# A change to a kernel

A Trainium2 kernel in Tile. Each change is traced through the code before it is run; then its result is given, and at the end why.

## The inputs

From the reference program:

~~~python
D_MODEL = 1024
BATCH = 1
SEQ = 256
DEPTH = 1
CHUNK = 64
GMLP_BLOCK = 128
GMLP_GROUPS = 4
GMLP_WIDTH = D_MODEL
GMLP_GROUP_DIM = GMLP_WIDTH // GMLP_GROUPS
SB_HEADS = 16
SB_HEAD_DIM = 64
SB_WIDTH = SB_HEADS * SB_HEAD_DIM
SB_QBLOCK = 128
D_FF = 2816
N_BRANCHES = 2
D_IN = 2 * GMLP_WIDTH + 3 * SB_WIDTH + N_BRANCHES * D_MODEL
EPS = 1e-6
DEPTH_2 = 2
N_HEADS = 16
HEAD_DIM = D_MODEL // N_HEADS
D_FF_2 = 4 * D_MODEL
N_A_LAYERS = DEPTH_2 // 2
N_B_LAYERS = DEPTH_2 - N_A_LAYERS
MOBA_BLOCK = 256
MOBA_TOPK = 3
MOBA_Q_CHUNK = 16
FOX_Q_BLOCK = 128
RMS_EPS = 1e-6
NEG_INF = -1e30
_drawn_inputs = setup_inputs
def setup_inputs(seed=0):
    out = dict(first_inputs(seed))
    for name, value in second_inputs(seed + 1).items():
        if name != "x":
            out[name + "_2"] = value
    return out
def setup_inputs(seed=0):
    import zlib
    import numpy as np
    out = dict(_drawn_inputs(seed))
    spreads = {}
    factors = {'b_gate': 5.164,
     'gmlp_ln_g': 4.17,
     'gmlp_ln_b': 3.738,
     'ff2_norm': 2.975,
     'attn_norm_2': 8.0,
     'kv_norm_2': 8.0,
     'mlp_norm_2': 3.553,
     'final_norm_2': 2.854}
    for name, (base, spread) in spreads.items():
        noise = np.random.default_rng([zlib.crc32(name.encode()), seed]).standard_normal(out[name].shape)
        drawn = base * np.exp(spread * noise) if base else spread * noise
        out[name] = __import__('jax').numpy.asarray(drawn.astype(out[name].dtype))
    for name, factor in factors.items():
        out[name] = (out[name] * factor).astype(out[name].dtype)
    return out
~~~

## The kernel

This version passes the check below. Parts that the changes do not touch are left out, as marked.

~~~python
from contextlib import ExitStack
import concourse.bass as bass
import concourse.tile as tile
from concourse import mybir
from concourse._compat import with_exitstack
F32 = mybir.dt.float32
F32R = mybir.dt.float32r
BF = mybir.dt.bfloat16
I32 = mybir.dt.int32
AF = mybir.ActivationFunctionType
OP = mybir.AluOpType
AX = mybir.AxisListType
D = 1024
T = 256
DFF = 2816
DFF2 = 4096
EPS = 1e-6
NEG = -1e30
RAW = 6
HI = 5
LO = 4
class Group:
    def __init__(self, ring, srcs, ktiles, xin, tok=False, stagger=0, wide=False):
        self.ring, self.srcs, self.ktiles, self.xin = ring, srcs, ktiles, xin
        self.tok, self.stagger, self.wide = tok, stagger, wide
        self.width = sum(c for _, _, c in srcs)
        self.banks = self.width // (128 if wide else 256)
        self.kph = 1024 // self.width
        self.ps = None
# ... lines 30 to 38 left out
):
    nc = tc.nc
    V, S, PE = nc.vector, nc.scalar, nc.tensor
    consts = ctx.enter_context(tc.tile_pool(name="consts", bufs=1))
    raws = ctx.enter_context(tc.tile_pool(name="raws", bufs=RAW))
    whis = ctx.enter_context(tc.tile_pool(name="whis", bufs=HI))
    wlos = ctx.enter_context(tc.tile_pool(name="wlos", bufs=LO))
    big = ctx.enter_context(tc.tile_pool(name="big", bufs=1))
    tmps = ctx.enter_context(tc.tile_pool(name="tmps", bufs=9))
    smalls = ctx.enter_context(tc.tile_pool(name="smalls", bufs=4))
    psum = ctx.enter_context(tc.tile_pool(name="psum", bufs=4, space=bass.MemoryType.PSUM))
    ctx.enter_context(tc.manual_schedule())
    def slot(i, shape, dt=F32, name="slot"):
        return big.tile(shape, dt, name=f"{name}{i}", tag=f"s{i}")
    def temp(dt=F32, name="tmp"):
        return tmps.tile([128, 768], dt, name=name, tag="tmp")
    def bank(ring):
        return psum.tile([128, 512], F32, name=f"ps{ring}", tag=f"ps{ring}")
    def flip(ring):
        return {"A": "B", "B": "A"}[ring]
    def both(ap):
        return ap.rearrange("p a t -> p (a t)")
    def raw32(ap):
        return ap.bitcast(F32)
    def v2(ap):
        return ap.rearrange("p (a b) -> p a b", a=2)
    def bc2(ap):
        return ap[:, None, :].to_broadcast([128, 2, T])
    halves, units, events, before, between = [], [], {}, {}, {}
    def at(u, fn, *a):
        events.setdefault(int(u), []).append((fn, a))
    def pre(u, fn, *a):
        before.setdefault(int(u), []).append((fn, a))
    def mid(u, fn, *a):
        between.setdefault(int(u), []).append((fn, a))
    def add(g):
        g.u0 = len(units)
        hs = []
        for k0 in range(0, g.ktiles, g.kph):
            hs.append(len(halves))
            halves.append((g, k0))
        n = len(hs) - g.stagger
        units.extend((g, [h]) for h in hs[:n])
        if g.stagger:
            units.append((g, hs[n:]))
        g.u1 = len(units) - 1
        return g
    raw_t, hi_t, lo_t = {}, {}, {}
    state = {"hi": 0, "lo": 0, "dma": 0}
    def issue_dma():
        h = state["dma"]
        if h >= len(halves):
            return
        state["dma"] += 1
        g, k0 = halves[h]
        t = raws.tile([128, g.kph, g.width], F32, name="raw", tag="raw")
        raw_t[h] = t
        off = 0
        for ap, c0, cols in g.srcs:
            ld = ap.shape[1]
            nc.sync.dma_start(
                t[:, :, off:off + cols],
                bass.AP(tensor=ap.tensor, offset=ap.offset + k0 * 128 * ld + c0,
                        ap=[[ld, 128], [128 * ld, g.kph], [1, cols]]))
            off += cols
    def split_hi(n):
        while state["hi"] <= min(n, len(halves) - 1):
            h = state["hi"]
            state["hi"] += 1
            hi_t[h] = whis.tile([128, 1024], F32R, name="whi", tag="whi")
            S.activation(hi_t[h], raw_t[h].rearrange("p k c -> p (k c)"), AF.Copy)
    def split_lo(n):
        while state["lo"] <= min(n, len(halves) - 1):
            h = state["lo"]
            state["lo"] += 1
            lo_t[h] = wlos.tile([128, 1024], F32R, name="wlo", tag="wlo")
            V.tensor_sub(lo_t[h], raw_t.pop(h).rearrange("p k c -> p (k c)"), raw32(hi_t[h]))
            issue_dma()
    def unit_mm(u):
        g, hs = units[u]
        if g.ps is None:
            g.ps = [bank(g.ring) for _ in range(g.banks)]
            g.started = [False] * g.banks
        seq = [(h, kl) for h in hs for kl in range(g.kph)]
        def mm(b, dst, lhsT, rhs, stop):
            PE.matmul(dst, lhsT, rhs, start=not g.started[b], stop=stop, skip_group_check=True)
            g.started[b] = True
        def ws(h, kl, b, parts=(0, 1, 2)):
            k = halves[h][1] + kl
            last = k == g.ktiles - 1
            if g.wide:
                col = kl * g.width + b * 128
                wh, wl = hi_t[h][:, col:col + 128], lo_t[h][:, col:col + 128]
                x = g.xin(k, b)
                if len(parts) == 3:
                    mm(b, g.ps[b][:, :T], wl, x[:, 0, :], False)
                    mm(b, g.ps[b], wh, both(x), last)
                for i in parts if len(parts) == 1 else ():
                    mm(b, g.ps[b][:, T:] if i == 1 else g.ps[b][:, :T], wl if i == 2 else wh,
                       x[:, int(i == 1), :], False)
                return
            for j in range(2):
                nt = 2 * b + j
                col = kl * g.width + nt * 128
                wh, wl = hi_t[h][:, col:col + 128], lo_t[h][:, col:col + 128]
                x = g.xin(k, nt)
                dst = g.ps[b][:, j * T:(j + 1) * T]
                for i in parts:
                    mm(b, dst, wl if i == 2 else wh, x[:, int(i == 1), :], last and j == 1 and i == 2)
        def tsm(h, kl, tok, chs):
            k = halves[h][1] + kl
            last = k == g.ktiles - 1
            nch = g.width // 512
            xh, xl = (g.xin(k, 0)[:, i, tok * 128:(tok + 1) * 128] for i in range(2))
            for ch in chs:
                col = kl * g.width + ch * 512
                b = tok * nch + ch
                mm(b, g.ps[b], xh, hi_t[h][:, col:col + 512], False)
                mm(b, g.ps[b], xh, lo_t[h][:, col:col + 512], False)
            for ch in chs:
                col = kl * g.width + ch * 512
                b = tok * nch + ch
                mm(b, g.ps[b], xl, hi_t[h][:, col:col + 512], last)
        if g.tok:
            nch = g.width // 512
            if len(hs) > 1:
                for b in range(g.banks):
                    for h, kl in seq:
                        tsm(h, kl, b // nch, (b % nch,))
            else:
                for h, kl in seq:
                    for tok in range(2):
                        tsm(h, kl, tok, range(nch))
        elif len(hs) > 1:
            for b in range(g.banks):
                for h, kl in seq:
                    ws(h, kl, b)
        elif u < 2:
            for b in range(g.banks):
                for i in range(3):
                    for h, kl in seq:
                        ws(h, kl, b, (i,))
        else:
            for h, kl in seq:
                for b in range(g.banks):
                    ws(h, kl, b)
    gains0 = tmps.tile([128, 768], F32, name="gains0", tag="tmp")
    V.memset(gains0[:, :128], 0.0)
    jp = consts.tile([128, 128], I32)
    nc.gpsimd.iota(jp, pattern=[[1, 128]], base=0, channel_multiplier=-1)
    ident = consts.tile([128, 128], F32)
    V.tensor_scalar(ident, jp, 0.0, None, op0=OP.is_equal)
    x_in = slot(0, [128, 2, D], name="xin")
    gains = consts.tile([128, 128], F32)
    V.memset(gains, 0.0)
    def rows(ap, r, n, dst=gains):
        nc.sync.dma_start(dst[r:r + n, :128], bass.AP(tensor=ap.tensor, offset=ap.offset, ap=[[128, n], [1, 128]]))
    def load_x(c0, cols):
        for t in range(2):
            nc.sync.dma_start(
                x_in[:, t, c0:c0 + cols],
                bass.AP(tensor=x.tensor, offset=x.offset + t * 128 * D + c0, ap=[[D, 128], [1, cols]]))
    load_x(0, 256)
    rows(ff1_norm, 0, 8, gains0)
    G_FF1, G_MIX, G_FF2, G_FIN, G_AT, G_KV, G_MLP, G_BG = 0, 8, 16, 24, 32, 48, 56, 72
    bs_bc = consts.tile([128, 4, 128], F32)
    w_s = consts.tile([128, 4, 128], F32)
    wf_raw = consts.tile([128, 8, 16], F32)
    bf_col = consts.tile([16, 1], F32)
    def load_consts():
        rows(mix_norm, G_MIX, 8)
        rows(ff2_norm, G_FF2, 8)
        rows(final_norm, G_FIN, 8)
        rows(attn_norm_2, G_AT, 16)
        rows(kv_norm_2, G_KV, 8)
        rows(mlp_norm_2, G_MLP, 16)
        rows(b_gate, G_BG, 16)
        for dst, ap, pat in (
                (w_s, gmlp_w_s, [[128, 128], [128 * 128, 4], [1, 128]]),
                (bs_bc, gmlp_b_s, [[0, 128], [128, 4], [1, 128]]),
                (wf_raw, w_f_2, [[16, 128], [128 * 16, 8], [1, 16]]),
                (bf_col, b_f_2, [[1, 16], [1, 1]])):
            nc.sync.dma_start(dst, bass.AP(tensor=ap.tensor, offset=ap.offset, ap=pat))
    gcol = consts.tile([128, 128], F32)
    gfa = consts.tile([128, 8], F32)
    ones = consts.tile([128, 128], F32)
    V.memset(ones, 1.0)
    eps = consts.tile([128, 1], F32)
    V.memset(eps, EPS)
    one = ones[:, 0:1]
    eps2 = consts.tile([128, 1], F32)
    V.memset(eps2, EPS * EPS)
    xT = consts.tile([128, 8, T], F32)
    identb = consts.tile([128, 128], BF)
    maskS = consts.tile([128, 2, 128], BF)
    maskF = consts.tile([128, 256], BF)
    tri = consts.tile([128, 128], F32R)
    nones = consts.tile([128, 128], F32R)
    dist = consts.tile([128, 384], F32)
    maskA = consts.tile([128, 384], F32)
    wmT = consts.tile([128, 4, 128], F32)
    def late_consts():
        V.tensor_copy(identb, ident)
        for j in range(2):
            V.tensor_scalar(maskS[:, j, :], jp, 0.0, NEG, op0=OP.is_le, op1=OP.mult)
            V.tensor_scalar(maskF[:, j * 128:(j + 1) * 128], jp, 0.0, NEG, op0=OP.is_gt, op1=OP.mult)
        V.tensor_scalar(tri, jp, 0.0, -1.0, op0=OP.is_le, op1=OP.mult)
        V.tensor_scalar(nones, ones, -1.0, None, op0=OP.mult)
        V.tensor_scalar(dist[:, 256:384], jp, -1.0, None, op0=OP.mult)
        V.tensor_copy(dist[:, 128:256], dist[:, 256:384])
        V.tensor_scalar(dist[:, 0:128], dist[:, 256:384], 128.0, None, op0=OP.add)
        V.memset(maskA[:, 0:128], 0.0)
        V.tensor_scalar(maskA[:, 128:256], jp, 0.0, NEG, op0=OP.is_gt, op1=OP.mult)
        V.tensor_scalar(maskA[:, 256:384], jp, 0.0, NEG, op0=OP.is_gt, op1=OP.mult)
    def w_s_prep(ring):
        p = bank(ring)
        for g in range(4):
            PE.transpose(p[:, g * 128:(g + 1) * 128], w_s[:, g, :], ident)
        V.tensor_copy(wmT, p.rearrange("p (g t) -> p g t", g=4))
        V.memset(wmT[64:128, :, 0:64], 0.0)
    def hn_tile():
        return [big.tile([128, 8, 2, T], F32R, name="hn", tag="hn")]
    def part(ts, k, i, n=1):
        per = 8 // len(ts) if len(ts) == 1 else 4
        v = ts[k // per][:, k % per:k % per + n, i, :]
        return v if n > 1 else v[:, 0, :]
    def xpair(ts, k):
        per = 8 // len(ts) if len(ts) == 1 else 4
        return ts[k // per][:, k % per]
    def split(hi, lo, src):
        S.activation(hi, src, AF.Copy)
        V.tensor_sub(lo, src, raw32(hi))
    def second(g, p, name="gs"):
        t = v2(temp(name=name)[:, :512])
        for j in range(2):
            S.activation(t[:, j, :], g.ps[2 * p + j][:, T:], AF.Copy)
        return t
    def first(g, p, t):
        for j in range(2):
            V.tensor_add(t[:, j, :], g.ps[2 * p + j][:, :T], t[:, j, :])
    def splits(n0, outs, i):
        for k in (n0, n0 + 1):
            for ts, cols in outs:
                if i == 0:
                    S.activation(part(ts, k, 0), xT[:, k, :], AF.Copy, scale=cols[:, k:k + 1])
                else:
                    V.scalar_tensor_tensor(part(ts, k, 1), xT[:, k, :], cols[:, k:k + 1], raw32(part(ts, k, 0)),
                                           op0=OP.mult, op1=OP.subtract)
    def resid(g, b, alpha, outs):
        xb = xT[:, 2 * b:2 * b + 2, :]
        V.scalar_tensor_tensor(xb, v2(g.ps[b]), alpha, xb, op0=OP.mult, op1=OP.add)
        splits(2 * b, outs, 0)
        splits(2 * b, outs, 1)
    def resid_wide(u, g, p, n0, alpha, outs):
        t = second(g, p, "rs")
        xb = xT[:, n0:n0 + 2, :]
        def add_on():
            V.scalar_tensor_tensor(xb, t, alpha, xb, op0=OP.mult, op1=OP.add)
            for j in range(2):
                V.scalar_tensor_tensor(xb[:, j, :], g.ps[2 * p + j][:, :T], alpha, xb[:, j, :],
                                       op0=OP.mult, op1=OP.add)
        pre(u + 1, add_on)
        mid(u + 1, splits, n0, outs, 0)
        pre(u + 2, splits, n0, outs, 1)
    R = {}
    def squares(half, cols=None):
        sq = []
        for b in (2 * half, 2 * half + 1):
            t = temp(name="sq")
            if cols is None:
                S.activation(v2(t[:, :512]), xT[:, 2 * b:2 * b + 2, :], AF.Square)
            else:
                for j in range(2):
                    k = 2 * b + j
                    S.activation(t[:, j * T:(j + 1) * T], xT[:, k, :], AF.Square, scale=cols[:, k:k + 1])
            sq.append(t[:, :512])
        return sq
    def norm_at(u, ring, two=False, cols=False, u0=None, fring=None):
        n = 512 if two else T
        gains_of = (None, gcol[:, G_FIN:G_FIN + 8]) if two else (None,)
        def a0():
            R.clear()
            R["acc"] = smalls.tile([128, 2, T], F32, name="acc", tag="acc", bufs=1)
            R["half"] = []
            for c in gains_of:
                sq = squares(0, c)
                V.tensor_add(sq[0], sq[0], sq[1])
                R["half"].append(sq[0])
        def a1():
            R["sq"] = [squares(1, c) for c in gains_of]
        def b():
            for i, (h, sq) in enumerate(zip(R["half"], R["sq"])):
                V.tensor_add(sq[0], sq[0], sq[1])
                V.tensor_add(h, h, sq[0])
                V.tensor_add(R["acc"][:, i, :], h[:, :T], h[:, T:])
        def c():
            p = bank(ring)
            R["p"] = p
            PE.matmul(p[:, :n], ones, both(R["acc"])[:, :n], start=True, stop=True)
            r = smalls.tile([128, T], F32, name="rstd", tag="rstd", bufs=2)
            S.activation(r, p[:, :T], AF.Sqrt, bias=eps, scale=1.0 / D)
            R["r"] = r
        def d():
            r = R["r"]
            V.reciprocal(r, r)
            if not two:
                e(r)
        def d2():
            r = smalls.tile([128, T], F32, name="rstd2", tag="rstd", bufs=2)
            S.activation(r, R["p"][:, :T], AF.Copy, scale=EPS)
            V.tensor_add(r, r, R["p"][:, T:2 * T])
            S.activation(r, r, AF.Sqrt, bias=eps2, scale=1.0 / D)
            V.reciprocal(r, r)
            e(r)
        def d3(ks):
            for k in ks:
                V.scalar_tensor_tensor(xT[:, k, :], xT[:, k, :], gcol[:, G_FIN + k:G_FIN + k + 1], R["r"],
                                       op0=OP.mult, op1=OP.mult)
        def e(r):
            R["bc"] = r
            if cols:
                rq = smalls.tile([128, T], F32, name="rq", tag="rq", bufs=1)
                V.tensor_scalar(rq, r, 0.125, None, op0=OP.mult)
                R["q"] = rq
        def f():
            r = R["bc"]
            p = bank(fring or ring)
            for t in range(2):
                PE.transpose(p[:, t * 128:(t + 1) * 128], r[:, t * 128:(t + 1) * 128], ident)
            rc = smalls.tile([128, 2], F32, name="rcol", tag="rcol", bufs=2)
            V.tensor_copy(rc, p[:, :T].rearrange("p (t c) -> p t c", t=2)[:, :, 0])
            R["col"] = rc
        pre(u + 1 if u0 is None else u0, a0)
        pre(u + 2, a1)
        mid(u + 2, b)
        v = u + 4 if two else u + 3
        at(v, c)
        if two:
            pre(v + 1, d2)
            pre(v + 4, d)
            for i in range(4):
                pre(v + 5 + i, d3, (2 * i, 2 * i + 1))
        else:
            pre(v + 1, d)
        if cols:
            at(v + 3, f)
    def colsof(base, i=0):
        return gcol[:, base + 8 * i:base + 8 * i + 8]
    A, B = "A", "B"
    cur = {}
    def hn_in(k, nt):
        return xpair(cur["hn"], k)
    def fixed_in(name):
        def f(k, nt):
            ts = cur[name]
            assert (id(ts), k) in ready, (name, k)
            return xpair(ts, k)
        return f
    ready = set()
    def hidden(name, slots):
        def mk():
            cur[name] = [slot(i, [128, 4, 2, T], F32R, name=name) for i in slots]
        return mk
    def put_hidden(u, name, nt, src):
        ts = cur[name]
        def lo():
            V.tensor_sub(part(ts, nt, 1, 2), src, raw32(part(ts, nt, 0, 2)))
            ready.update((id(ts), nt + j) for j in range(2))
        S.activation(part(ts, nt, 0, 2), src, AF.Copy)
        pre(u + 1, lo)
    def ffn(ring, name, wg, wu, wd, slots):
        r, lead = ring, None
        for i in range(DFF // 256):
            g = add(Group(r, [(wg, 256 * i, 256), (wu, 256 * i, 256)], 8, hn_in, wide=True))
            if lead is None:
                lead = g
                at(g.u0, hidden(name, slots))
                norm_at(g.u0, flip(r), u0=None if g.u0 else 2)
            def gate2(g=g):
                g.gate = second(g, 0, "gt")
            def gate1(g=g):
                first(g, 0, g.gate)
                V.tensor_mul(g.gate, g.gate, bc2(R["bc"]))
            def gate0(g=g):
                S.activation(g.gate, g.gate, AF.Silu)
                g.up = second(g, 1, "ut")
            def up1(g=g):
                first(g, 1, g.up)
                V.tensor_mul(g.up, g.up, bc2(R["bc"]))
                V.tensor_mul(g.up, g.up, g.gate)
            def up0(g=g, i=i):
                put_hidden(g.ev + 2, name, 2 * i, g.up)
            g.ev = max(g.u1, lead.u0 + 4)
            at(g.ev, gate2)
            pre(g.ev + 1, gate1)
            mid(g.ev + 1, gate0)
            pre(g.ev + 2, up1)
            mid(g.ev + 2, up0)
            r = flip(r)
        return down(r, wd, DFF // 128, fixed_in(name))
    def down(r, w, ktiles, xin, stagger=2):
        return [add(Group((r, flip(r))[i], [(w, 512 * i, 512)], ktiles, xin, stagger=i * stagger, wide=True))
                for i in range(2)]
    g1, u1, d1 = ff1_w_gate[0], ff1_w_up[0], ff1_w_down[0]
    ff1 = ffn(A, "ffa", g1, u1, d1, (1, 2, 3, 4, 5, 6))
    def resid_to(gs, alpha, bases, second=(8, 2)):
        outs = []
        def mk():
            cur["hn"] = hn_tile()
            outs.append((cur["hn"], bases[0]()))
        def mk2():
            if len(bases) > 1:
                cur["hn2"] = [slot(i, [128, 4, 2, T], F32R, name="kv") for i in second]
                outs.append((cur["hn2"], bases[1]()))
        at(gs[0].u1, mk)
        at(gs[0].u1, mk2)
        for i in range(4):
            if len(gs) > 1:
                g, p = gs[i // 2], i % 2
                u = g.u1 + p * (1 if g.stagger else 2)
                at(u, lambda u=u, g=g, p=p, i=i: resid_wide(u, g, p, 2 * i, alpha, outs))
            else:
                at(gs[0].u1 + i // 2, lambda i=i: resid(gs[0], i, alpha, outs))
    resid_to(ff1, 0.5, [lambda: colsof(G_MIX)])
    win = w_in[0]
    r = flip(ff1[1].ring)
    gates = []
    for i in range(4):
        gates.append(add(Group(r, [(win, 5120 + i * 512, 512)], 8, hn_in, wide=True)))
        r = flip(r)
    norm_at(gates[0].u0, flip(gates[0].ring), cols=True, fring=gates[0].ring)
    at(gates[0].u0 + 1, late_consts)
    at(gates[0].u0 + 1, w_s_prep, flip(gates[0].ring))
    lnp = {}
    def ln_load():
        lnp["t"] = slot(2, [128, 2, D], name="lnp")
        for i, ap in enumerate((gmlp_ln_g, gmlp_ln_b)):
            S.dma_start(lnp["t"][:, i, :], bass.AP(tensor=ap.tensor, offset=ap.offset, ap=[[0, 128], [1, D]]))
    at(gates[0].u0 + 3, ln_load)
    def gate_evac(u, g, q, p):
        i, nt = q // 2, 4 * (q % 2) + 2 * p
        if nt == 0:
            cur["gate", i] = slot((0, 7)[i], [128, 8, T], name="gate")
        t = second(g, p, "gl")
        def g1():
            first(g, p, t)
            V.tensor_mul(t, t, bc2(R["bc"]))
        def g0():
            for j in range(2):
                S.activation(cur["gate", i][:, nt + j, :], t[:, j, :], AF.Sigmoid,
                             bias=gcol[:, G_BG + 8 * i + nt + j:G_BG + 8 * i + nt + j + 1])
        pre(u + 1, g1)
        mid(u + 1, g0)
    for q, g in enumerate(gates):
        for p in range(2):
            u = max(g.u1, gates[0].u0 + 4) + p
            at(u, gate_evac, u, g, q, p)
    gv = add(Group(r, [(win, D, D)], 8, hn_in, tok=True))
    gu = []
    for i in range(2):
        r = flip(r)
        gu.append(add(Group(r, [(win, 512 * i, 512)], 8, hn_in, wide=True)))
    def gv_evac(b):
        if b == 0:
            cur["gv"] = slot(8, [128, 2, D], name="gv")
        t, ch = divmod(b, 2)
        S.activation(cur["gv"][:, t, ch * 512:(ch + 1) * 512], gv.ps[b], AF.Gelu, scale=R["col"][:, t:t + 1])
    def gu_evac(u, b):
        if b == 0:
            cur["u"] = slot(1, [128, 8, T], name="u")
        t = second(gu[b // 2], b % 2, "ul")
        def g1():
            first(gu[b // 2], b % 2, t)
            V.tensor_mul(t, t, bc2(R["bc"]))
        pre(u + 1, g1)
        mid(u + 1, S.activation, cur["u"][:, 2 * b:2 * b + 2, :], t, AF.Gelu)
    def ln_stats():
        mv = smalls.tile([128, 8, 2], F32, name="mv", tag="mv", bufs=1)
        for i in range(8):
            t, g = divmod(i, 4)
            st = smalls.tile([128, 6], F32, name="st", tag="st", bufs=4)
            V.bn_stats(st, cur["gv"][:, t, g * 256:(g + 1) * 256])
            V.bn_aggr(mv[:, i, :], st)
        rs = smalls.tile([128, 8], F32, name="lnr", tag="lnr", bufs=1)
        S.activation(rs, mv[:, :, 1], AF.Sqrt, bias=eps, scale=1.0)
        V.reciprocal(rs, rs)
        lnp["mv"], lnp["rs"] = mv, rs
    def ln_apply(hf, t):
        for g in (2 * hf, 2 * hf + 1):
            i = 4 * t + g
            xg = cur["gv"][:, t, g * 256:(g + 1) * 256]
            V.tensor_scalar(xg, xg, lnp["mv"][:, i, 0:1], lnp["rs"][:, i:i + 1],
                            op0=OP.subtract, op1=OP.mult)
        c = slice(hf * 512, (hf + 1) * 512)
        xt = cur["gv"][:, t, c]
        V.tensor_mul(xt, xt, lnp["t"][:, 0, c])
        V.tensor_add(xt, xt, lnp["t"][:, 1, c])
    SP = r
    def spatial_pe(b):
        p = cur["sp", b] = bank(SP)
        for j in range(2):
            ct = 2 * b + j
            for n in range(2):
                PE.matmul(p[:, (2 * j + n) * 128:(2 * j + n + 1) * 128],
                          cur["gv"][:, n, ct * 128:(ct + 1) * 128], wmT[:, b, :], start=True, stop=True)
    def spatial_evac(u, b):
        if b == 0:
            cur["ya"] = [slot(i, [128, 4, 2, T], F32R, name="ya") for i in (3, 4)]
        t = temp(name="sm")
        V.tensor_add(t[:, :512].rearrange("p (a b) -> p a b", a=4),
                     cur["sp", b].rearrange("p (a b) -> p a b", a=4),
                     bs_bc[:, b, None, :].to_broadcast([128, 4, 128]))
        V.tensor_mul(v2(t[:, :512]), v2(t[:, :512]), cur["u"][:, 2 * b:2 * b + 2, :])
        yh, yl = (part(cur["ya"], 2 * b, i, 2) for i in range(2))
        S.activation(yh, v2(t[:, :512]), AF.Copy)
        mid(u, V.tensor_sub, yl, v2(t[:, :512]), raw32(yh))
# ... lines 555 to 572 left out
        def b():
            for i in range(2):
                V.tensor_sub(qk[:, 2 * i + 1], ts[i], raw32(qk[:, 2 * i]))
            cur["qk", gi] = qk
        pre(u + 1, b)
    def v_evac(g, ch, s):
        if ch == 0:
            cur["v"] = slot(s, [128, 2, D], name="v")
        for t in range(2):
            S.activation(cur["v"][:, t, ch * 512:(ch + 1) * 512], g.ps[t], AF.Copy, scale=R["col"][:, t:t + 1])
    def qkv_groups(ring, wq, q0, wk, k0, wv, v0, kin, slots, vslot, wait=0):
        def xin(k, nt):
            return hn_in(k, nt) if nt < 2 else kin(k, nt)
        qs = []
        def qk(gi):
            g = add(Group(ring, [(wq, q0 + 256 * gi, 256), (wk, k0 + 256 * gi, 256)], 8, xin))
            g.ev = max(g.u1, qs[0].u0 + wait + gi if qs else g.u0 + wait)
            at(g.ev, qk_evac, g.ev, g, gi, slots)
            qs.append(g)
        def vg(ch):
            g = add(Group(ring, [(wv, v0 + 512 * ch, 512)], 8, kin, tok=True))
            at(g.u1, v_evac, g, ch, vslot)
            vs.append(g)
        vs = []
        qk(0)
        qk(1)
        vg(0)
        qk(2)
        vg(1)
        qk(3)
        return qs, vs
    def pair_units(qs, vs, step, lag, first=1):
        us = []
        for p in range(8):
            u = max(qs[p // 2].ev + 1, vs[p // 4].u1 + 1 - lag, qs[0].u0 + first)
            if us:
                u = max(u, us[-1] + step)
            us.append(u)
        return us
    def qk_of(p):
        qk = cur["qk", p // 2]
        return [qk[:, i, p % 2, :] for i in range(4)]
    def pv(u, p, w, O, name):
# ... lines 616 to 625 left out
        S.activation(part(ts, p, 0), O[:, 0:256], AF.Copy)
        def lo():
            V.tensor_sub(part(ts, p, 1), O[:, 0:256], raw32(part(ts, p, 0)))
            ready.add((id(ts), p))
        pre(u + 1, lo)
    def scores(banks, c, n, left, right, cl, cr, start):
        for i, j in ((0, 0), (0, 1), (1, 0)):
            for h in range(2):
                rw = slice(64 * h, 64 * h + 64)
                PE.matmul(banks[h][:, c:c + n], left[i][rw, cl:cl + 128], right[j][rw, cr:cr + n],
                          start=start and i + j == 0, stop=i == 1, skip_group_check=True)
    sb = {}
    def stick_1(ring, p):
        qh, ql, kh, kl = qk_of(p)
        hb = [bank(ring), bank(ring)]
        sb[p] = hb
        scores(hb, 0, 256, (kh, kl), (qh, ql), 0, 0, True)
        scores(hb, 256, 128, (kh, kl), (qh, ql), 128, 128, False)
        a = temp(name="za")
        for h in range(2):
            PE.matmul(v2(hb[h])[:, :, 0:128], identb, maskS, start=False, stop=True, skip_group_check=True)
            V.tensor_scalar(a[:, h * 384:h * 384 + 384], hb[h][:, :384], 30.0, None, op0=OP.min)
        sb[p, "a"] = a
    def stick_2(p):
        a = sb[p, "a"]
        S.activation(a, a, AF.Exp)
        S.activation(a, a, AF.Ln, bias=one)
    def stick_2b(p):
        hb = sb[p]
        a = sb[p, "a"]
        for h in range(2):
            ah = a[:, h * 384:h * 384 + 384]
            V.tensor_max(ah, hb[h][:, :384], ah)
        h, l = temp(F32R, name="sph"), temp(F32R, name="spl")
        S.activation(h, a, AF.Copy)
        sb[p, "s"] = (h, l)
    def stick_2c(p):
        h, l = sb[p, "s"]
        V.tensor_sub(l, sb[p, "a"], raw32(h))
# ... lines 665 to 676 left out
    def stick_4(u, p):
        pv(u, p, sb[p, "w"], sb[p][0], "yb")
    QR = flip(SP)
# ... lines 680 to 693 left out
    def brA_evac(g, i, b):
        n0 = 4 * i + 2 * b
        ga = cur["gate", 0][:, n0:n0 + 2, :]
        V.tensor_mul(ga, ga, v2(g.ps[b]))
    for i, g in enumerate(brA):
        for b in range(2):
            at(g.u1, brA_evac, g, i, b)
    def brB_evac(banks):
        if banks[0] == 0:
            cur["mg"] = [slot(i, [128, 4, 2, T], F32R, name="mg") for i in (3, 4)]
        ts = []
        mg = cur["mg"]
        def lo(i):
            b = banks[i]
            V.tensor_sub(part(mg, 2 * b, 1, 2), ts[i], raw32(part(mg, 2 * b, 0, 2)))
            ready.update((id(mg), 2 * b + j) for j in range(2))
# ... lines 710 to 722 left out
    ff2 = ffn(flip(wout[1].ring), "ffb", ff2_w_gate[0], ff2_w_up[0], ff2_w_down[0], (5, 6, 7, 8, 0, 1))
    resid_to(ff2, 0.5, [lambda: gfa])
    def soft_1(ring, p, terms, ct=None):
        qh, ql, kh, kl = qk_of(p)
# ... lines 727 to 731 left out
        mx = smalls.tile([128, 2, 2], F32, name="mx", tag="mx", bufs=3)
# ... lines 733 to 746 left out
    def soft_2(p):
        s, mx = sb[p, "s"]
        sm = smalls.tile([128, 4], F32, name="sm", tag="smx", bufs=3)
        V.memset(sm, 0.0)
        cols = ((0, 256), (256, 384), (384, 640), (640, 768))
        for i, (a, b) in enumerate(cols):
            S.activation(s[:, a:b], s[:, a:b], AF.Exp, bias=mx[:, i:i + 1], accum_out=sm[:, i:i + 1])
        sb[p, "m"] = sm
    def soft_2b(p):
        s, sm = sb[p, "s"][0], sb[p, "m"]
        V.reciprocal(sm, sm)
        for i, (a, b) in enumerate(((0, 256), (256, 384), (384, 640), (640, 768))):
            V.tensor_scalar(s[:, a:b], s[:, a:b], sm[:, i:i + 1], None, op0=OP.mult)
# ... lines 760 to 771 left out
    def soft_4(u, p, name):
        pv(u, p, sb[p, "w"], sb[p][0], name)
    slopes = [2.0 ** (-8.0 * (i + 1) / 16) for i in range(16)]
    def moba_bias(h):
        if h % 5 == 0 and h < 15:
            cur["bias", h // 5] = slot(2 + h // 5, [128, 5, 384], name="bias")
        if h < 15:
            bt = cur["bias", h // 5][:, h % 5, :]
        else:
            bt = cur["bias", 3] = consts.tile([128, 384], F32, name="bias15")
        V.scalar_tensor_tensor(bt, dist, -slopes[h], maskA, op0=OP.mult, op1=OP.add)
    def moba_terms(h):
        bt = cur["bias", h // 5][:, h % 5, :] if h < 15 else cur["bias", 3]
        return bt[:, :256], bt[:, 256:]
    def fox_terms(h):
        ncb = cur["ncb"][h // 8][:, h % 8, :]
        return ncb, ncb[:, :128]
    def soft_attention(qs, vs, ring, name, terms, first, ct=None):
        for p, u in enumerate(pair_units(qs, vs, 2, 2, first)):
            at(u, soft_1, ring, p, terms, ct)
            at(u, soft_2, p)
            (at if any(g.ev == u + 1 for g in qs) else mid)(u + 1, soft_2b, p)
            at(u + 2, soft_3, p)
            at(u + 3, soft_4, u + 3, p, name)
    def mlp(ring, name, w, slots):
        r, lead = ring, None
        for i in range(8):
            g = add(Group(r, [(w, 512 * i, 512)], 8, hn_in, wide=True))
            if i == 0:
                at(g.u0, hidden(name, slots))
                norm_at(g.u0, flip(r))
            def evac(u, g, i, p):
                t = second(g, p, "rl")
                def e1():
                    first(g, p, t)
                    V.scalar_tensor_tensor(t, t, 0.0, bc2(R["bc"]), op0=OP.max, op1=OP.mult)
                def e0():
                    S.activation(t, t, AF.Square)
                    put_hidden(u + 1, name, 4 * i + 2 * p, t)
                pre(u + 1, e1)
                mid(u + 1, e0)
            lead = g if i == 0 else lead
            for p in range(2):
                u = max(g.u1, lead.u0 + 4) + p
                at(u, evac, u, g, i, p)
            r = flip(r)
        return r
    for h in range(16):
        at(ff2[0].u0 - 43 + h, moba_bias, h)
    wqkv = moba_w_qkv_2[0]
    r = flip(ff2[1].ring)
    qs, vs = qkv_groups(r, wqkv, 0, wqkv, D, wqkv, 2 * D, hn_in, (1, 7), 0, wait=7)
    norm_at(qs[0].u0, flip(r), two=True, cols=True)
    at(qs[0].u1, hidden("oa", (8, 5)))
    wo = add(Group(r, [(w_o_2[0], 0, D)], 8, fixed_in("oa"), stagger=2))
    soft_attention(qs, vs, flip(r), "oa", moba_terms, 8)
    resid_to([wo], 1.0, [lambda: colsof(G_MLP)])
    r = mlp(flip(r), "ma", w_up_2[0], (2, 3, 4, 0, 1, 6, 7, 5))
    dn = down(r, w_down_2[0], 32, fixed_in("ma"))
    resid_to(dn, 1.0, [lambda: colsof(G_AT, 1), lambda: colsof(G_KV)])
    def kv_in(k, nt):
        return xpair(cur["hn2"], k)
    FR = flip(dn[1].ring)
    FP = flip(FR)
    qs, vs = qkv_groups(FR, fox_w_q_2[0], 0, w_kv_2, 0, w_kv_2, D, kv_in, (0, 1), 6, wait=5)
    norm_at(qs[0].u0, FP, cols=True)
    fx = {}
    def fox_f0():
        fx["wf"] = wf = slot(7, [128, 2, 8, 128], F32R, name="wf")
        nc.gpsimd.memset(raw32(wf), 0.0)
        split(wf[:, 0, :, 0:16], wf[:, 1, :, 0:16], wf_raw)
        fx["sel"] = sel = slot(3, [128, 16, 128], F32R, name="sel")
        V.tensor_copy(sel, ident[:, 0:16, None].to_broadcast([128, 16, 128]))
    def fox_f1():
        wf = fx["wf"]
        p = bank(FP)
        for k in range(8):
            h, l = (kv_in(k, 0)[:, i, :] for i in range(2))
            PE.matmul(p[:, :T], wf[:, 0, k, :], h, start=k == 0, stop=False, skip_group_check=True)
            PE.matmul(p[:, :T], wf[:, 0, k, :], l, start=False, stop=False, skip_group_check=True)
            PE.matmul(p[:, :T], wf[:, 1, k, :], h, start=False, stop=k == 7, skip_group_check=True)
        fx["p"] = p
    def fox_f2():
        fv, av = temp(name="f")[:16, :T], temp(name="fa")[:16, :T]
        V.tensor_mul(fv, fx["p"][:16, :T], R["bc"][:16, :])
        V.tensor_scalar(fv, fv, bf_col[:, 0:1], None, op0=OP.add)
        V.tensor_scalar(av, fv, -30.0, None, op0=OP.max)
        S.activation(av, av, AF.Exp, scale=-1.0)
        S.activation(av, av, AF.Ln, bias=one[:16])
        fx["f"] = fv, av
        fx["cpad"] = cpad = temp(name="cpad")
        nc.gpsimd.memset(cpad[:, :512], 0.0)
    def fox_f3():
        fv, av = fx["f"]
        cpad = fx["cpad"]
        V.scalar_tensor_tensor(fv, av, -1.0, fv, op0=OP.mult, op1=OP.min)
        V.tensor_tensor_scan(cpad[:16, :T], one[:16].to_broadcast([16, T]), fv, 0.0, OP.mult, OP.add)
        V.tensor_scalar(cpad[:16, T:512], cpad[:16, :T], -1.0, None, op0=OP.mult)
        ch, cl = temp(F32R, name="cph"), temp(F32R, name="cpl")
        split(ch[:, :T], cl[:, :T], cpad[:, T:512])
        fx["cc"] = (fx["sel"], ch, cl)
    def fox_f3b():
        cpad = fx["cpad"]
        p = bank(FP)
        for t in range(2):
            PE.transpose(p[:, t * 128:(t + 1) * 128], cpad[:, t * 128:(t + 1) * 128], ident)
        ct = smalls.tile([128, 2, 16], F32, name="ct", tag="ct", bufs=1)
        for t in range(2):
            V.tensor_copy(ct[:, 1 - t, :], p[:, t * 128:t * 128 + 16])
        cur["ct"] = ct
        cur["ncb"] = [slot(4, [128, 8, T], name="ncb"), slot(5, [128, 8, T], name="ncb")]
    def fox_f4(j):
        sel, ch, cl = fx["cc"]
        for b in range(2 * j, 2 * j + 2):
            p = bank(FP)
            for i in range(2):
                h = 2 * b + i
                for c, s in enumerate((ch, cl)):
                    PE.matmul(p[:, i * T:(i + 1) * T], sel[:, h, :], s[:, :T], start=c == 0, stop=c == 1,
                              skip_group_check=True)
            dst = cur["ncb"][b // 4][:, 2 * b % 8:2 * b % 8 + 2, :]
            S.activation(dst, v2(p), AF.Copy)
# ... lines 894 to 907 left out
    last = add(Group(r, [(w_down_2[1], 0, D)], 32, fixed_in("mb"), tok=True, stagger=4))
    fin = {}
    def x_back():
        fin["x"] = slot(2, [128, 2, D], name="xtok")
        gs = big.tile([128, 2, D], F32, name="fings", tag="hn")
# ... lines 913 to 922 left out
    def finish():
        sss, rs, ys = [], [], {}
        for t in range(2):
            sss.append(smalls.tile([128, 3], F32, name="ss", tag="ss", bufs=2))
            rs.append(smalls.tile([128, 1], F32, name="fr", tag="fr", bufs=2))
            V.memset(sss[t], 0.0)
        def add(t, hf, n=1):
            w = 512 // n
            for i in range(n):
                c = hf * 512 + i * w
                xh = fin["x"][:, t, c:c + w]
                V.tensor_add(xh, xh, last.ps[2 * t + hf][:, i * w:(i + 1) * w])
                S.activation(fin["sq"][:, c:c + w], xh, AF.Square, accum_out=sss[t][:, hf + i:hf + i + 1])
        def gain(t, hf):
            y = ys[t, hf] = temp(name="yo")[:, :512]
            V.tensor_mul(y, fin["x"][:, t, hf * 512:(hf + 1) * 512], fin["g"][:, hf * 512:(hf + 1) * 512])
        def norm(t):
            V.reduce_sum(rs[t], sss[t], axis=AX.X)
            S.activation(rs[t], rs[t], AF.Sqrt, bias=eps, scale=1.0 / D)
        def store(t):
            V.reciprocal(rs[t], rs[t])
            V.tensor_scalar(ys[t, 0], ys[t, 0], rs[t], None, op0=OP.mult)
            if t:
                S.activation(ys[t, 1], ys[t, 1], AF.Copy, scale=rs[t])
            else:
                V.tensor_scalar(ys[t, 1], ys[t, 1], rs[t], None, op0=OP.mult)
            for hf in range(2):
                (S if t and hf else nc.sync).dma_start(
                    bass.AP(tensor=out.tensor, offset=out.offset + t * 128 * D + hf * 512,
                            ap=[[D, 128], [1, 512]]), ys[t, hf])
        add(0, 0)
        gain(0, 0)
        add(0, 1)
        gain(0, 1)
        norm(0)
        store(0)
        add(1, 0)
        gain(1, 0)
        add(1, 1, 2)
        gain(1, 1)
        norm(1)
        store(1)
    at(last.u1 - 3, S.preload_act_table, AF.Sqrt)
    at(last.u1, finish)
    issue_dma()
    load_x(256, 256)
    issue_dma()
    load_x(512, 512)
    for _ in range(RAW - 2):
        issue_dma()
    S.preload_act_table(AF.Copy)
    p = bank(A)
    warm = bank(A)
    def warm_up(n):
        for _ in range(n):
            PE.transpose(warm[:, :128], ident, ident)
    cur["hn"] = hn_tile()
    xps = {}
    def first_half():
        g = halves[0][0]
        state["hi"] = state["lo"] = 1
        wh, wl = whis.tile([128, 1024], F32R, name="whi", tag="whi"), wlos.tile([128, 1024], F32R, name="wlo", tag="wlo")
        hi_t[0], lo_t[0] = wh, wl
        wh, wl = (t.rearrange("p (k c) -> p k c", c=g.width) for t in (wh, wl))
        w = raw_t.pop(0)
        parts = [slice(i * 128, i * 128 + 128) for i in range(g.banks)]
        return ([lambda c=c: S.activation(wh[:, :, c], w[:, :, c], AF.Copy) for c in parts],
                [lambda c=c: V.tensor_sub(wl[:, :, c], w[:, :, c], raw32(wh[:, :, c])) for c in parts])
    def x_turn(b):
        xps[b] = bank(B)
        for t in range(2):
            for j in range(2):
                k = 2 * b + j
                PE.transpose(xps[b][:, j * T + t * 128:j * T + (t + 1) * 128],
                             x_in[:, t, k * 128:(k + 1) * 128], ident)
    def x_bank(b, whi=(), wlo=()):
        if b not in xps:
            x_turn(b)
        p = xps[b]
        for j in range(2):
            S.activation(part(cur["hn"], 2 * b + j, 0), p[:, j * T:(j + 1) * T], AF.Copy,
                         scale=gcol[:, 2 * b + j:2 * b + j + 1])
        for fn in whi:
            fn()
        for j in range(2):
            k = 2 * b + j
            V.scalar_tensor_tensor(part(cur["hn"], k, 1), p[:, j * T:(j + 1) * T], gcol[:, k:k + 1],
                                   raw32(part(cur["hn"], k, 0)), op0=OP.mult, op1=OP.subtract)
        for fn in wlo:
            fn()
    warm_up(10)
    x_turn(0)
    PE.transpose(p[:, :128], gains0[:, :128], ident)
    V.tensor_copy(gcol[:, 0:8], p[:, 0:8])
    warm_up(6)
    x_bank(0, *first_half())
    issue_dma()
    x_bank(1)
    warm_up(6)
    def x_keep():
        for b in range(4):
            if b % 2:
                V.tensor_copy(xT[:, 2 * b:2 * b + 2, :], v2(xps[b]))
            else:
                S.activation(xT[:, 2 * b:2 * b + 2, :], v2(xps[b]), AF.Copy)
    for i, fn in ((1, x_keep), (1, lambda: x_bank(3)), (0, lambda: x_bank(2))):
        events.setdefault(i, []).insert(0, (fn, ()))
    def all_gains():
        p = bank(A)
        PE.transpose(p[:, :128], gains, ident)
        V.tensor_copy(gcol[:, 8:128], p[:, 8:128])
        V.tensor_mul(gfa, gcol[:, G_FIN:G_FIN + 8], gcol[:, G_AT:G_AT + 8])
    at(2, load_consts)
    at(7, all_gains)
    for u in range(len(units)):
        for fn, a in before.get(u, []):
            fn(*a)
        split_hi(units[u][1][-1] + HI - 2)
        split_lo(units[u][1][-1] + LO - 2)
        for fn, a in between.get(u, []):
            fn(*a)
        unit_mm(u)
        for fn, a in events.get(u, []):
            fn(*a)
    for u in sorted(events):
        assert u < len(units), u
_INS = [
    "x", "ff1_norm", "ff1_w_gate", "ff1_w_up", "ff1_w_down", "mix_norm", "w_in", "b_gate", "gmlp_ln_g",
    "gmlp_ln_b", "gmlp_w_s", "gmlp_b_s", "w_branch_a", "w_branch_b", "w_out", "ff2_norm", "ff2_w_gate",
    "ff2_w_up", "ff2_w_down", "final_norm", "attn_norm_2", "moba_w_qkv_2", "fox_w_q_2", "w_o_2",
    "kv_norm_2", "w_kv_2", "w_f_2", "b_f_2", "mlp_norm_2", "w_up_2", "w_down_2", "final_norm_2",
]
_OUTS = [((1, 256, 1024), "float32")]
def kernel(**inputs):
# ... lines 1057 to 1060 left out
    from concourse.bass_utils import run_bass_kernel_spmd as _run
    nc = _bacc.Bacc("TRN2", target_bir_lowering=False, num_devices=1)
    arrays, args = {}, []
    for name in _INS:
        a = _np.ascontiguousarray(inputs[name])
        arrays[f"in_{name}_dram"] = a
        args.append(nc.dram_tensor(f"in_{name}_dram", a.shape, _mybir.dt.from_np(a.dtype), kind="ExternalInput").ap())
    for i, (shape, dtype) in enumerate(_OUTS):
        dt = _mybir.dt.from_np(_np.dtype(dtype))
        args.append(nc.dram_tensor(f"out_{i}_dram", shape, dt, kind="ExternalOutput").ap())
# ... lines 1071 to 1076 left out
~~~

## The check

Each version is built for the chip and then run in the instruction-level simulator with its race detector on. The run must end, and the outputs must be finite and agree with the reference within bounds. A version can fail by a data race, a semaphore race, a deadlock, NaN or inf, wrong values, a read of memory that it has not written, or a refusal by the build. The simulator fills memory that was never written with NaN and refuses most reads of bytes that still belong to an earlier tile. Tile gives a tile its slot at its first write; tiles of one tag take their slots in the order in which the code first writes them, while other ready work may be reordered; a deadlock over slots is found when the kernel is built. The race detector takes semaphore waits and drains, with what follows from them, as order. Queue order serves between TensorE's matmuls and transposes, except in the row-tile case below; on another engine it does not order a compute instruction's write after an earlier compute instruction's read, whatever the distance. It also counts as data races, when nothing orders them, two engines on one PSUM bank and 32-partition quadrant, reads included; two matmuls from different row tiles of one tiling mode into one bank and quadrant; and two Pool instructions in which different Q7 cores both read or both write the same 16 partitions, the cores being counted from each operand's start partition. A wait on an engine's compute instruction covers its earlier compute instructions. Most reads of SBUF or PSUM bytes last written under another tensor's name are refused, padding included.

## Change 1, to the kernel above

~~~diff
--- before.py
+++ after.py
@@ -130,9 +130,10 @@
                 col = kl * g.width + b * 128
                 wh, wl = hi_t[h][:, col:col + 128], lo_t[h][:, col:col + 128]
                 x = g.xin(k, b)
-                if len(parts) == 3:
-                    mm(b, g.ps[b][:, :T], wl, x[:, 0, :], False)
-                    mm(b, g.ps[b], wh, both(x), last)
+                if parts == "hi":
+                    mm(b, g.ps[b], wh, both(x), False)
+                elif parts == "lo":
+                    mm(b, g.ps[b][:, :T], wl, x[:, 0, :], last)
                 for i in parts if len(parts) == 1 else ():
                     mm(b, g.ps[b][:, T:] if i == 1 else g.ps[b][:, :T], wl if i == 2 else wh,
                        x[:, int(i == 1), :], False)
@@ -171,17 +172,19 @@
                         tsm(h, kl, tok, range(nch))
         elif len(hs) > 1:
             for b in range(g.banks):
-                for h, kl in seq:
-                    ws(h, kl, b)
+                for i in ("hi", "lo") if g.wide else ((0, 1, 2),):
+                    for h, kl in seq:
+                        ws(h, kl, b, i)
         elif u < 2:
             for b in range(g.banks):
                 for i in range(3):
                     for h, kl in seq:
                         ws(h, kl, b, (i,))
         else:
-            for h, kl in seq:
-                for b in range(g.banks):
-                    ws(h, kl, b)
+            for i in ("hi", "lo") if g.wide else ((0, 1, 2),):
+                for h, kl in seq:
+                    for b in range(g.banks):
+                        ws(h, kl, b, i)
     gains0 = tmps.tile([128, 768], F32, name="gains0", tag="tmp")
     V.memset(gains0[:, :128], 0.0)
     jp = consts.tile([128, 128], I32)
@@ -191,15 +194,14 @@
     x_in = slot(0, [128, 2, D], name="xin")
     gains = consts.tile([128, 128], F32)
     V.memset(gains, 0.0)
-    def rows(ap, r, n, dst=gains):
-        nc.sync.dma_start(dst[r:r + n, :128], bass.AP(tensor=ap.tensor, offset=ap.offset, ap=[[128, n], [1, 128]]))
-    def load_x(c0, cols):
-        for t in range(2):
-            nc.sync.dma_start(
-                x_in[:, t, c0:c0 + cols],
-                bass.AP(tensor=x.tensor, offset=x.offset + t * 128 * D + c0, ap=[[D, 128], [1, cols]]))
-    load_x(0, 256)
-    rows(ff1_norm, 0, 8, gains0)
+    def rows(ap, r, n, dst=gains, eng=nc.sync):
+        eng.dma_start(dst[r:r + n, :128], bass.AP(tensor=ap.tensor, offset=ap.offset, ap=[[128, n], [1, 128]]))
+    def load_x(eng, b):
+        eng.dma_start(
+            x_in[:, :, b * 256:(b + 1) * 256],
+            bass.AP(tensor=x.tensor, offset=x.offset + b * 256, ap=[[D, 128], [128 * D, 2], [1, 256]]))
+    rows(ff1_norm, 0, 8, gains0, S)
+    load_x(nc.sync, 0)
     G_FF1, G_MIX, G_FF2, G_FIN, G_AT, G_KV, G_MLP, G_BG = 0, 8, 16, 24, 32, 48, 56, 72
     bs_bc = consts.tile([128, 4, 128], F32)
     w_s = consts.tile([128, 4, 128], F32)
@@ -237,19 +239,22 @@
     dist = consts.tile([128, 384], F32)
     maskA = consts.tile([128, 384], F32)
     wmT = consts.tile([128, 4, 128], F32)
-    def late_consts():
-        V.tensor_copy(identb, ident)
-        for j in range(2):
-            V.tensor_scalar(maskS[:, j, :], jp, 0.0, NEG, op0=OP.is_le, op1=OP.mult)
-            V.tensor_scalar(maskF[:, j * 128:(j + 1) * 128], jp, 0.0, NEG, op0=OP.is_gt, op1=OP.mult)
-        V.tensor_scalar(tri, jp, 0.0, -1.0, op0=OP.is_le, op1=OP.mult)
-        V.tensor_scalar(nones, ones, -1.0, None, op0=OP.mult)
-        V.tensor_scalar(dist[:, 256:384], jp, -1.0, None, op0=OP.mult)
-        V.tensor_copy(dist[:, 128:256], dist[:, 256:384])
-        V.tensor_scalar(dist[:, 0:128], dist[:, 256:384], 128.0, None, op0=OP.add)
-        V.memset(maskA[:, 0:128], 0.0)
-        V.tensor_scalar(maskA[:, 128:256], jp, 0.0, NEG, op0=OP.is_gt, op1=OP.mult)
-        V.tensor_scalar(maskA[:, 256:384], jp, 0.0, NEG, op0=OP.is_gt, op1=OP.mult)
+    def late_consts(i):
+        if i == 0:
+            V.tensor_copy(identb, ident)
+            for j in range(2):
+                V.tensor_scalar(maskS[:, j, :], jp, 0.0, NEG, op0=OP.is_le, op1=OP.mult)
+                V.tensor_scalar(maskF[:, j * 128:(j + 1) * 128], jp, 0.0, NEG, op0=OP.is_gt, op1=OP.mult)
+        elif i == 1:
+            V.tensor_scalar(tri, jp, 0.0, -1.0, op0=OP.is_le, op1=OP.mult)
+            V.tensor_scalar(nones, ones, -1.0, None, op0=OP.mult)
+            V.tensor_scalar(dist[:, 256:384], jp, -1.0, None, op0=OP.mult)
+            V.tensor_copy(dist[:, 128:256], dist[:, 256:384])
+        else:
+            V.tensor_scalar(dist[:, 0:128], dist[:, 256:384], 128.0, None, op0=OP.add)
+            V.memset(maskA[:, 0:128], 0.0)
+            V.tensor_scalar(maskA[:, 128:256], jp, 0.0, NEG, op0=OP.is_gt, op1=OP.mult)
+            V.tensor_scalar(maskA[:, 256:384], jp, 0.0, NEG, op0=OP.is_gt, op1=OP.mult)
     def w_s_prep(ring):
         p = bank(ring)
         for g in range(4):
@@ -306,7 +311,8 @@
         for b in (2 * half, 2 * half + 1):
             t = temp(name="sq")
             if cols is None:
-                S.activation(v2(t[:, :512]), xT[:, 2 * b:2 * b + 2, :], AF.Square)
+                src = v2(xps[b]) if R["first"] else xT[:, 2 * b:2 * b + 2, :]
+                S.activation(v2(t[:, :512]), src, AF.Square)
             else:
                 for j in range(2):
                     k = 2 * b + j
@@ -318,19 +324,18 @@
         gains_of = (None, gcol[:, G_FIN:G_FIN + 8]) if two else (None,)
         def a0():
             R.clear()
+            R["first"] = u == 0
             R["acc"] = smalls.tile([128, 2, T], F32, name="acc", tag="acc", bufs=1)
-            R["half"] = []
-            for c in gains_of:
-                sq = squares(0, c)
-                V.tensor_add(sq[0], sq[0], sq[1])
-                R["half"].append(sq[0])
+            R["half"] = [squares(0, c) for c in gains_of]
         def a1():
             R["sq"] = [squares(1, c) for c in gains_of]
-        def b():
-            for i, (h, sq) in enumerate(zip(R["half"], R["sq"])):
+            for sq in R["half"]:
                 V.tensor_add(sq[0], sq[0], sq[1])
-                V.tensor_add(h, h, sq[0])
-                V.tensor_add(R["acc"][:, i, :], h[:, :T], h[:, T:])
+        def b(i):
+            h, sq = R["half"][i][0], R["sq"][i]
+            V.tensor_add(sq[0], sq[0], sq[1])
+            V.tensor_add(h, h, sq[0])
+            V.tensor_add(R["acc"][:, i, :], h[:, :T], h[:, T:])
         def c():
             p = bank(ring)
             R["p"] = p
@@ -370,7 +375,9 @@
             R["col"] = rc
         pre(u + 1 if u0 is None else u0, a0)
         pre(u + 2, a1)
-        mid(u + 2, b)
+        mid(u + 2, b, 0)
+        if two:
+            mid(u + 3, b, 1)
         v = u + 4 if two else u + 3
         at(v, c)
         if two:
@@ -428,7 +435,7 @@
                 V.tensor_mul(g.up, g.up, g.gate)
             def up0(g=g, i=i):
                 put_hidden(g.ev + 2, name, 2 * i, g.up)
-            g.ev = max(g.u1, lead.u0 + 4)
+            g.ev = max(g.u1, lead.u0 + 4 + (lead.u0 == 0))
             at(g.ev, gate2)
             pre(g.ev + 1, gate1)
             mid(g.ev + 1, gate0)
@@ -439,6 +446,9 @@
     def down(r, w, ktiles, xin, stagger=2):
         return [add(Group((r, flip(r))[i], [(w, 512 * i, 512)], ktiles, xin, stagger=i * stagger, wide=True))
                 for i in range(2)]
+    at(10, w_s_prep, B)
+    for i in range(3):
+        at(13 + 2 * i, late_consts, i)
     g1, u1, d1 = ff1_w_gate[0], ff1_w_up[0], ff1_w_down[0]
     ff1 = ffn(A, "ffa", g1, u1, d1, (1, 2, 3, 4, 5, 6))
     def resid_to(gs, alpha, bases, second=(8, 2)):
@@ -467,8 +477,6 @@
         gates.append(add(Group(r, [(win, 5120 + i * 512, 512)], 8, hn_in, wide=True)))
         r = flip(r)
     norm_at(gates[0].u0, flip(gates[0].ring), cols=True, fring=gates[0].ring)
-    at(gates[0].u0 + 1, late_consts)
-    at(gates[0].u0 + 1, w_s_prep, flip(gates[0].ring))
     lnp = {}
     def ln_load():
         lnp["t"] = slot(2, [128, 2, D], name="lnp")
@@ -817,7 +825,7 @@
             r = flip(r)
         return r
     for h in range(16):
-        at(ff2[0].u0 - 43 + h, moba_bias, h)
+        at(ff2[0].u0 + 2 + h, moba_bias, h)
     wqkv = moba_w_qkv_2[0]
     r = flip(ff2[1].ring)
     qs, vs = qkv_groups(r, wqkv, 0, wqkv, D, wqkv, 2 * D, hn_in, (1, 7), 0, wait=7)
@@ -965,12 +973,14 @@
     at(last.u1 - 3, S.preload_act_table, AF.Sqrt)
     at(last.u1, finish)
     issue_dma()
-    load_x(256, 256)
+    load_x(S, 1)
+    S.preload_act_table(AF.Sqrt)
     issue_dma()
-    load_x(512, 512)
-    for _ in range(RAW - 2):
+    load_x(S, 2)
+    issue_dma()
+    load_x(S, 3)
+    for _ in range(RAW - 3):
         issue_dma()
-    S.preload_act_table(AF.Copy)
     p = bank(A)
     warm = bank(A)
     def warm_up(n):
@@ -1025,7 +1035,7 @@
                 V.tensor_copy(xT[:, 2 * b:2 * b + 2, :], v2(xps[b]))
             else:
                 S.activation(xT[:, 2 * b:2 * b + 2, :], v2(xps[b]), AF.Copy)
-    for i, fn in ((1, x_keep), (1, lambda: x_bank(3)), (0, lambda: x_bank(2))):
+    for i, fn in ((2, x_keep), (1, lambda: x_bank(3)), (0, lambda: x_bank(2))):
         events.setdefault(i, []).insert(0, (fn, ()))
     def all_gains():
         p = bank(A)
~~~

### Trace

1. The hunks in the diff's order:
 - `ws`: wide groups take `parts` of "hi" or "lo"; touches the PSUM banks of a group, and the start and stop flags.
 - `unit_mm`: the loop over "hi" and "lo" goes outside the halves, and in the last branch outside the banks too.
 - `rows`, `load_x`: an engine argument; one DMA per 256 columns of `x_in`.
 - `late_consts(i)`: three parts.
 - `squares`, `norm_at`: first norm squares `xps` in PSUM; adds move to `a1`; `b(i)`, with `mid(u + 3, b, 1)` for `two`. Tags tmp and acc.
 - `g.ev`: one unit later for the first ffn.
 - `w_s_prep` goes to unit 10 on ring B, `late_consts` to units 13, 15, 17.
 - `moba_bias` goes from `ff2[0].u0 - 43 + h` to `+ 2 + h`; tags s2, s3, s4.
 - Prologue DMA order, and `preload_act_table(AF.Sqrt)`.
 - `x_keep` from event 1 to event 2.

2. Do all `ws` calls still reach a matmul? `parts` is "hi", "lo", a one-tuple for u < 2, or (0, 1, 2). A string of length two skips the single-part loop. (0, 1, 2) comes only where `g.wide` is false and reaches the loop over j. No wide call keeps the default argument, so no product is lost.

3. Does the reordered accumulation keep its flags? For a wide group from unit 4 on, the first matmul into bank b is `mm(b, g.ps[b], wh, both(x), False)`, with start true and 512 columns. By the Trainium skill's page on PSUM, start clears the bits of the whole 2 KiB bank in the written quadrants; later matmuls add. The "lo" pass then adds wl times x hi to columns 0..255. For units 0 and 1 of group 0, `(0,)` starts columns 0..255, `(1,)` finds clear bits in 256..511 and overwrites, and units 2 and 3 add. Sums are the old terms in another order.

4. The last "hi" matmul has stop false, so columns 256..511 never see stop. Does that harm a read? The same skill page says last_mm has no observable effect, and every `mm` passes `skip_group_check=True`. Closed.

5. Are weight slots held longer? In a staggered unit of two halves h and h+1, `split_hi` reaches h+4: five whi tiles for HI = 5. `split_lo` reaches h+3: four for LO = 4. The "lo" pass ends within the same unit, so the next split's wait is on earlier matmuls only.

6. The prologue DMAs: the destination `x_in[:, :, b*256:(b+1)*256]` is [128, 2, 256]; the source `[[D, 128], [128 * D, 2], [1, 256]]` gives row t*128 + p. Block b feeds k = 2b and 2b+1, which `x_turn(b)` reads. Blocks 0..3 cover 1024 columns. Weight DMAs issued: 1 + 1 + 1 + (6 - 3) = 6 for RAW = 6. Further `issue_dma()` follows `x_bank(0, *first_half())`, where half 0 has been read. `gains0` is still memset before its DMA. ScalarE may issue plain DMAs.

7. Are the `xps` banks defined and alive for the new reads? Ring B first writes: xps[0] and xps[1] in the prologue, xps[2] at event 0, xps[3] at event 1. `a0` and `a1` both run in `before` of unit 2, since `u0=2` and u + 2 = 2. All four exist. The values are unscaled transposes of x, which `x_keep` copies to xT, so the squares are equal. `R["first"] = u == 0` follows `R.clear()`, and is false for every other norm.

8. Can the fifth B tile deadlock? `c` at event 3 takes the slot of xps[0], whose last reader is `x_keep` at event 2. Group 1 needs four B banks at unit 4: those of xps[1], [2], [3], all read by event 2, then the norm's bank, read by Sqrt within `c`. Every wait points backwards in the code. ScalarE and VectorE both read these banks; Tile orders two engines on one bank within a tensor.

9. `g.ev` for group 0 is max(3, 5) = 5. Banks are read at event 5, before 6, between 6, and before 7. `all_gains` at event 7 takes an A bank after that, and group 2 at unit 8 the others. `R["bc"]` is set before unit 4 and first used before 6. Group 1 has ev = 7, as with max(7, 4); its last bank read is before unit 9.

10. `w_s_prep` at event 10 on B: group 1's banks are free from step 9; its bank is copied out in the same event, and group 3 begins at unit 12. `w_s` is loaded by `load_consts` at event 2. `ident` and `jp` are written in the prologue. Each part of `late_consts` reads `dist[:, 256:384]` after part 1 wrote it. No reader of these constants comes earlier than before.

11. Temp slots: `two` now holds four squares from `a0` and four from `a1`. With Q = `qs[0].u0`, the second down group is staggered, so the last rs tile is written at event Q. Sequence in tag tmp: rs n, squares n+1..n+4 before Q+1, n+5..n+8 before Q+2. Tile n+8 is within nine of n, and n itself is done in `add_on` before Q+1. Does the eighth square need an unfreed tile? It needs n-1, an rs finished before Q. Tile n+9 takes n. `b(0)` at Q+2 and `b(1)` at Q+3 free the rest before `qk_evac` at Q+7 or later. With one gain set only four squares are held.

12. Is acc complete? `c` for `two` runs at event Q+4, after `b(1)` between Q+3; otherwise `b(0)` runs at u + 2 and `c` at u + 3.

13. `moba_bias`: `ffn` returns the down groups, so `ff2[0].u0` is 44 units past the lead, and the old place was the lead's u0 + 1. Down spans 11 + 10 units; the biases fall on units 2..17 of it. Do tags s2, s3, s4 hold something live? The earlier tiles of these tags, lnp, ya and mg among them, end before ff2; ffb uses 5, 6, 7, 8, 0, 1. The first reader, `soft_1`, is at Q + 8 at the earliest, past `ff2[0].u0` + 17.

14. `preload_act_table(AF.Sqrt)` in place of Copy: the Trainium skill's page on ScalarE lists copy as filler in every set, and the table needed later is placed by the compiler. No value depends on it.

15. `qk_evac`, `soft_1`, `stick_3`, `soft_3`, `brB_evac`, `x_back` and `kernel` are partly left out; no printed change reaches into them.

16. No fault stands. The riskiest new access is the ScalarE Square of `xps` with the later reuse of those banks; `(2, x_keep)` ahead of `at(v, c)` at unit 3 closes it. Next is the tmp count for `two`, closed by the rs release before Q+1. The forecast is that the version passes.

Verdict before the run: it passes the check (chance of passing: 90 in 100).

### Result

The version passed the check. It also gave the right result on a Trainium2 chip.

## Why change 1 passed

A near version deadlocked:

~~~text
DeadlockException: Deadlock detected!
Tile psA_599 (needed by I-600, InstMatmult from kernel.py::261) is waiting for a slot of tag 'psA' (without tag= or offset=, a tile's tag is its name) of pool 'psum' (bufs=4); all of that tag's slots are held by psA_504, psA_505, psA_506, psA_507.
Tile raw_616 (needed by I-617, InstDMACopy from kernel.py::99) is waiting for a slot of tag 'raw' (without tag= or offset=, a tile's tag is its name) of pool 'raws' (bufs=6); all of that tag's slots are held by raw_431, raw_462, raw_497, raw_532, raw_557, raw_580.
If the tiles on a line above must be live at the same time, raise bufs= for their tag or give some of them another tag.
[cut]
~~~

From that version to this one:

~~~diff
--- before.py
+++ after.py
@@ -447,5 +447,5 @@
         return [add(Group((r, flip(r))[i], [(w, 512 * i, 512)], ktiles, xin, stagger=i * stagger, wide=True))
                 for i in range(2)]
-    at(11, w_s_prep, A)
+    at(10, w_s_prep, B)
     for i in range(3):
         at(13 + 2 * i, late_consts, i)
~~~

The change most easily breaks at the new place of `w_s_prep`, which takes one PSUM bank. `at(10, w_s_prep, B)` keeps it right. Group 1 owns ring B in units 4 to 7; with `g.ev` = 7, its last bank read is `up1`, before unit 9. Group 3 takes B at unit 12. At event 10 ring B is therefore free, and `V.tensor_copy(wmT, ...)` empties the bank in the same event.

The near version has `at(11, w_s_prep, A)`. Group 2 holds all four A banks in units 8 to 11, and its `g.ev` is 11. The `w_s_prep` call is registered before `ffn`, so it runs ahead of `gate2` in event 11, and the group's last reads come before unit 13. The message agrees: `psA_599` finds four slots held by `psA_504` to `psA_507`, likely group 2's banks, with I-600 likely the transpose in `w_s_prep`. The `wmT` copy waits for that transpose, and the `first` adds that help free the banks follow it in the code on VectorE. The stalled `raw_616` is likely a consequence.

The rule comes from the message and the code: under `manual_schedule`, a tile waits for a slot whose readers the code writes later, behind work on their engine that waits for that tile. The build stops, so nothing reaches a chip.

The trace in hindsight. The forecast was right. Step 10 decided it, with the bank dates of step 9. Two details are false. Step 10: "Each part of `late_consts` reads `dist[:, 256:384]`"; part 0 writes `identb`, `maskS` and `maskF` and reads no `dist`; parts 1 and 2 do. Step 9: group 2 takes "the others"; those are three, and it needs four, so it also takes the `all_gains` bank, which that event's one VectorE read of it, the `V.tensor_copy` into `gcol`, frees. Step 16 ranked the `xps` squares and the tmp count as riskiest and passed over `w_s_prep`, where the near version failed. The result settles the `xps` reuse and the tmp count for this check, and the values on a chip. Step 15 set the left-out bodies aside; the pass covers them.

To carry over. When a helper that takes a PSUM bank moves to another unit of a hand-ordered schedule, count the ring's banks there, and check that the held banks' last readers are written before the helper's first write, including the order within one event list.
